# A change to a kernel

A Trainium2 kernel in raw Bass. Each change is traced through the code before it is run; then its result is given, and at the end why.

## The inputs

From the reference program:

~~~python
D_MODEL = 1024
BATCH = 1
SEQ = 512
DEPTH = 2
DEC_BATCH = 8
DEC_SEQ = 16
PAST_LEN = 256
CHUNK = 64
HEAD_DIM = 64
N_MLSTM_HEADS = 4
N_ATT_HEADS = 8
N_POOL_GROUPS = 4
POOL_GROUP_DIM = 64
POOL_WINDOWS = (2, 4, 8, 16)
POOL_HIST = 15
D_MLSTM = N_MLSTM_HEADS * HEAD_DIM
D_ATT = N_ATT_HEADS * HEAD_DIM
D_POOL = N_POOL_GROUPS * POOL_GROUP_DIM
D_MIX = D_MLSTM + D_ATT + D_POOL
N_IDX_HEADS = 4
D_IDX = 64
TOPK_MAX = 256
IDX_QBLK = 32
N_BUCKETS = 32
MAX_DISTANCE = 128
D_FF = 2816
N_EXPERTS = 8
TOP_K = 2
D_FF_EXPERT = 1408
N_DENSE = (DEPTH + 1) // 2
N_MOE = DEPTH // 2
D_IN = 4 * D_MLSTM + 2 * N_MLSTM_HEADS + 3 * D_ATT + N_IDX_HEADS * D_IDX + D_IDX + N_IDX_HEADS + D_POOL
FORGET_BIAS = 3.0
EPS = 1e-6
kernel_name = 'hybrid_streaming_mlstm_dsa_pool_step'
_drawn_inputs = setup_inputs
def setup_inputs(seed: int = 0) -> dict:
    key = jax.random.key(seed)
    keys = list(jax.random.split(key, 40))
    counter = [0]
    def nrm(shape, scale=1.0):
        k = keys[counter[0]]
        counter[0] += 1
        return jax.random.normal(k, shape, jnp.float32) * scale
    D = D_MODEL
    inputs = {
        'x_prompt': nrm((BATCH, SEQ, D)),
        'x_sample': nrm((DEC_BATCH, DEC_SEQ, D)),
        'c_prompt': nrm((BATCH, D)),
        'c_sample': nrm((DEC_BATCH, D)),
        'cache_k': nrm((DEPTH, DEC_BATCH, PAST_LEN, N_ATT_HEADS, HEAD_DIM)),
        'cache_v': nrm((DEPTH, DEC_BATCH, PAST_LEN, N_ATT_HEADS, HEAD_DIM)),
        'cache_kidx': nrm((DEPTH, DEC_BATCH, PAST_LEN, D_IDX)),
        'state_C': nrm((DEPTH, DEC_BATCH, N_MLSTM_HEADS, HEAD_DIM, HEAD_DIM), 0.5),
        'state_n': nrm((DEPTH, DEC_BATCH, N_MLSTM_HEADS, HEAD_DIM)),
        'state_m': nrm((DEPTH, DEC_BATCH, N_MLSTM_HEADS)),
        'state_pool': nrm((DEPTH, DEC_BATCH, POOL_HIST, D_POOL)),
        'rel_bias': nrm((N_BUCKETS, N_ATT_HEADS), 0.5),
        'norm_g': 1.0 + nrm((DEPTH, 2, D), 0.02),
        'w_ada': nrm((DEPTH, D, 6 * D), 0.5 * D ** -0.5),
        'b_ada': nrm((DEPTH, 6 * D), 0.02),
        'w_in': nrm((DEPTH, D, D_IN), D ** -0.5),
        'b_gates': jnp.concatenate([nrm((DEPTH, N_MLSTM_HEADS), 0.1),
                                    FORGET_BIAS + nrm((DEPTH, N_MLSTM_HEADS), 0.1)], axis=-1),
        'w_pool': nrm((DEPTH, N_POOL_GROUPS, POOL_GROUP_DIM, POOL_GROUP_DIM), POOL_GROUP_DIM ** -0.5),
        'pool_scale': 1.0 + nrm((DEPTH, D_POOL), 0.02),
        'w_out': nrm((DEPTH, D_MIX, D), D_MIX ** -0.5),
        'w1': nrm((N_DENSE, D, D_FF), D ** -0.5),
        'w3': nrm((N_DENSE, D, D_FF), D ** -0.5),
        'w2': nrm((N_DENSE, D_FF, D), D_FF ** -0.5),
        'w_router': nrm((N_MOE, D, N_EXPERTS), D ** -0.5),
        'b_router': nrm((N_MOE, N_EXPERTS), 0.01),
        'we1': nrm((N_MOE, N_EXPERTS, D, D_FF_EXPERT), D ** -0.5),
        'we3': nrm((N_MOE, N_EXPERTS, D, D_FF_EXPERT), D ** -0.5),
        'we2': nrm((N_MOE, N_EXPERTS, D_FF_EXPERT, D), D_FF_EXPERT ** -0.5),
        'final_g': 1.0 + nrm((D,), 0.02),
    }
    return inputs
def setup_inputs(seed=0):
    import zlib
    import numpy as np
    out = dict(_drawn_inputs(seed))
    spreads = {}
    factors = {'pool_scale': 4.941, 'b_router': 5.067, 'final_g': 2.933}
    for name, (base, spread) in spreads.items():
        noise = np.random.default_rng([zlib.crc32(name.encode()), seed]).standard_normal(out[name].shape)
        drawn = base * np.exp(spread * noise) if base else spread * noise
        out[name] = __import__('jax').numpy.asarray(drawn.astype(out[name].dtype))
    for name, factor in factors.items():
        out[name] = (out[name] * factor).astype(out[name].dtype)
    return out
~~~

## The kernel

This version passes the check below. Parts that the changes do not touch are left out, as marked.

~~~python
import math
from contextlib import ExitStack
import numpy as np
import concourse.bass as bass
from concourse import mybir
P = 128
D = 1024
KD = D // P
TP = 512
NB, TS = 8, 16
T = TP + NB * TS
NT = T // P
NTP = TP // P
DEPTH = 2
PAST = 256
NH, HD = 8, 64
# ... lines 17 to 20 left out
KEYS_S = PAST + TS
SEL_P = min(256, TP // 4)
SEL_S = min(256, KEYS_S // 4)
# ... lines 24 to 29 stand in the diff
MARK = -3e38
SCALE = HD ** -0.5
NBUK = 32
NREL = 640
# ... lines 34 to 36 left out
NSLOT = 4
SLOT = 2816
Z_CHUNKS = ["mq", "mk", "mo", "mv", "iq", "ik", "aq0", "aq1", "ak0", "ak1", "av0", "av1", "pu"]
OUT_CHUNKS = 4
W2_CHUNKS = [2, 2, 2, 1, 1]
EXPERT_CHUNKS = NF + len(W2_CHUNKS)
# ... lines 43 to 50 left out
def shape_constants():
# ... lines 52 to 56 left out
    c["causal"] = np.stack([caus, np.where(own, caus, NEG)], 1).astype(np.float32)
    c["batch_of"] = (p[:, None] // TS == np.arange(NB)).astype(np.float32)
    c["batch_row"] = np.broadcast_to((p[None, :] // TS == np.arange(NB)[:, None]).reshape(1, -1),
# ... lines 60 to 66 stand in the diff
    c["restart"] = np.broadcast_to(rst, (MH, PADS)).copy()
    rel = np.arange(NREL) - (TP - 1)
    half, exact = NBUK // 2, NBUK // 4
    n = np.abs(rel)
# ... lines 71 to 85 left out
class Tally:
    def __init__(self):
        self.count, self.step, self.i, self.start = {}, {}, None, {}
    def add(self, name, n=1):
        self.count[name] = self.count.get(name, 0) + n
# ... lines 91 to 93 left out
        if self.i is None or name not in self.step:
            return c
        return self.i * self.step[name] + (c - self.first * self.step[name])
    def enter(self, i, steps, first=0):
        self.i, self.step, self.first = i, steps, first
        self.start = dict(self.count)
    def leave(self, trips):
        for name, c in self.count.items():
            used = c - self.start.get(name, 0)
            assert used == self.step.get(name, 0), (name, used, self.step.get(name))
            self.count[name] = c + used * (trips - 1)
        self.i = None
def z_units():
    out, b = [], 0
    for q, chunk in enumerate(Z_CHUNKS):
# ... lines 109 to 116 left out
            b += 2
        if chunk == "ik":
            for t in range(NT):
# ... lines 120 to 126 stand in the diff
    AX = mybir.AxisListType.X
    ctx = ExitStack()
    with ctx:
        def sb(name, shape):
            return ctx.enter_context(nc.sbuf_tensor(name, shape, F32))
        def sem(name):
            return ctx.enter_context(nc.semaphore(name))
        def along(ap, axis, n):
            u = ap.unsqueeze(axis)
            s = list(u.shape)
            s[axis] = n
            return u.broadcast_to(s)
        XT = sb("residual_t", [P, KD, T])
        HT = sb("hidden_t", [P, KD, T])
        MIX = sb("mix_t", [P, KD, T])
        WR = sb("weight_ring", [P, NSLOT, SLOT])
        MOD = sb("modulation_t", [P, DEPTH, 6 * KD, 1 + NB])
        VEC = sb("vectors_t", [P, 2 * P])
        ident = sb("ident", [P, P])
        ones = sb("ones", [P, P])
# ... lines 147 to 157 left out
        REG = sb("region", [P, 16400])
        TMP = sb("scratch", [P, 4750])
        V_ADA, V_NORM, V_FIN, V_POOL = 0, DEPTH * 6 * KD, P, P + KD
        def carver(t):
            at = [0]
            def carve(*shape, parts=P):
                n = int(np.prod(shape))
                v = t[0:parts, at[0]:at[0] + n]
                at[0] += n
                assert at[0] <= t.shape[1], at[0]
                names = "abcd"[:len(shape)]
                if len(shape) > 1:
                    v = v.rearrange(f"p ({' '.join(names)}) -> p {' '.join(names)}",
                                    **{k: s for k, s in zip(names[1:], shape[1:])})
                return v
            return carve
# ... lines 174 to 178 left out
        MQ, MK = r(2, T), r(2, T)
        IQ, IK = r(2, T), r(T)
        AV = r(NT, NH * HD)
        MVA = r(NT, MH, HD + 1)
        MO = r(NT, MH * HD)
# ... lines 184 to 190 stand in the diff
        CT9 = r(KD, 1 + NB)
        restart = carver(MIX[:, 0:2, :].rearrange("p k t -> p (k t)"))(PADS, parts=MH)
        batch_row = carver(SEL[:, :])(NB, P)
        h = carver(HTf)
# ... lines 195 to 227 left out
        KOUT, KIO, PUO = h(2, NH * HD), h(NT, HD), h(2, 2 * P)
        g = carver(TMP)
        RS, NT2, NTS = g(T), g(2, T), g(P)
# ... lines 231 to 239 stand in the diff
        stage_done = sem("stage_done")
        act_link, dve_link = sem("act_link"), sem("dve_link")
        weights_in = [sem(f"weights_in{s}") for s in range(NSLOT)]
        weights_used = sem("weights_used")
        x_in, consts_in, bias_out, bias_in = sem("x_in"), sem("consts_in"), sem("bias_out"), sem("bias_in")
        silu_c_ready, bias_row_ready = sem("silu_c_ready"), sem("bias_row_ready")
        squares_ready, root_ready = sem("squares_ready"), sem("root_ready")
        scaled_ready, modulated = sem("scaled_ready"), sem("modulated")
        state_in, state_out = sem("state_in"), sem("state_out")
        forget_abs_ready, softplus_ready = sem("forget_abs_ready"), sem("softplus_ready")
        exponents_ready, gates_ready, decay_rows_ready = sem("exponents_ready"), sem("gates_ready"), sem("decay_rows_ready")
        tokens_ready = sem("tokens_ready")
        masked_q_ready = sem("masked_q_ready")
        intra_logs_ready = sem("intra_logs_ready")
        max_rows_ready, decays_log_ready, decays_ready = sem("max_rows_ready"), sem("decays_log_ready"), sem("decays_ready")
        pool_rows_ready = sem("pool_rows_ready")
        intra_ready, key_weights_ready, h_ready, state_ready = sem("intra_ready"), sem("key_weights_ready"), sem("h_ready"), sem("state_ready")
        kidx_in, kidx_t_ready = sem("kidx_in"), sem("kidx_t_ready")
        relu_ready, relu_used = sem("relu_ready"), sem("relu_used")
        bias_head_in = [sem("bias_head_in0"), sem("bias_head_in1")]
        bias_head_used = sem("bias_head_used")
        logits_ready, exp_ready, probs_ready, pv_done = sem("logits_ready"), sem("exp_ready"), sem("probs_ready"), sem("pv_done")
        q_blocks_ready = sem("q_blocks_ready")
        kv_in = [sem("kv_in0"), sem("kv_in1")]
        kv_t_done, k_t_ready = sem("kv_t_done"), sem("k_t_ready")
# ... lines 265 to 272 stand in the diff
        UNITS = z_units()
        STATE_INS = 16 * 6
        STATE_OUTS = 2 * 16 * 3
        tiles = lambda t: slice(t * P, (t + 1) * P)
        SAMPLE = slice(TP, T)
# ... lines 278 to 282 left out
        ctx.enter_context(nc.allow_non_contiguous_dma(reason="a few rows of gate biases and states"))
        block = ctx.enter_context(nc.Block())
        @block.sync
        def _(sp):
            n = Tally()
            slots = Tally()
            def chunk(parts):
                q = slots.count.get("q", 0)
                slots.count["q"] = q + 1
                before = n.add("weights_used") - NSLOT
                if q >= NSLOT:
                    sp.wait_ge(weights_used, before)
                for dst, src in parts(WR[:, q % NSLOT, :]):
                    sp.dma_start(dst, src).then_inc(weights_in[q % NSLOT], 16)
            def rows(w):
                return w.rearrange("(k p) n -> p k n", p=P)
            def cols(w, spans):
                total = sum(s[1] for s in spans)
                def parts(slot):
# ... lines 302 to 308 left out
            sp.dma_start(XIN[:, 0:NTP, :], a["x_prompt"].rearrange("a (t p) d -> p (a t) d", p=P)).then_inc(x_in, 16)
            sp.dma_start(XIN[:, NTP, :], a["x_sample"].rearrange("b t d -> (b t) d")).then_inc(x_in, 16)
            for l in range(DEPTH):
                w = a["w_ada"][l, :, :].rearrange("(k p) (m n) -> m p k n", p=P, n=D)
                first = 0
                if l == 0:
                    first = 1
                    for part in range(4):
                        chunk(cols(w[0, :, :, :], [(256 * part, 256)]))
                with sp.Fori(first, 6) as i:
                    n.enter(i, {"weights_used": 4}, first)
                    q0 = slots.count.get("q", 0)
# ... lines 321 to 325 left out
            for l in range(DEPTH):
# ... lines 327 to 332 left out
                             "ik": [(C_IK, HD), (C_IK, HD), (C_MI, 8), (C_IW, 4)]}[name]
                    chunk(cols(w, spans))
# ... lines 335 to 341 stand in the diff
                    if l % 2 == 0:
                        w1, w3 = (a[x][l // 2, :, :].rearrange("(k p) (e n) -> e p k n", p=P, e=2) for x in ("w1", "w3"))
                        w2 = a["w2"][l // 2, :, :].rearrange("(e k p) n -> e p k n", p=P, e=2)
# ... lines 345 to 351 stand in the diff
                            return [(view[:, :, 0, :], w1[:, :, tiles(f)]), (view[:, :, 1, :], w3[:, :, tiles(f)])]
                        chunk(up)
                    at = 0
# ... lines 355 to 362 stand in the diff
                for dst, src in pairs:
                    pool.dma_start(dst, src).then_inc(s, 16)
            def after(stage):
                pool.wait_ge(stage_done, 3 * (STAGES.index(stage) + 1))
            load(consts_in,
# ... lines 368 to 371 left out
                 (ROWS[0:V_NORM, 0, :], a["b_ada"].rearrange("l (k p) -> (l k) p", p=P)),
                 (ROWS[V_NORM:P, 0, :], a["norm_g"].rearrange("l i (k p) -> (l i k) p", p=P)),
# ... lines 374 to 379 stand in the diff
            for hd in range(NH):
                load(bias_in, (BS[hd * TS:(hd + 1) * TS, :],
                               bass.AP(bias_rows.tensor, hd * P * NREL + TP - 1 - PAST, [[NREL - 1, TS], [1, KEYS_S]])))
            for l in range(DEPTH):
# ... lines 384 to 427 left out
                for t in range(NT):
                    pool.wait_ge(k_rows_ready, l * NT + t + 1)
                    dst = (o["new_k_prompt"][l, 0, tiles(t), :, :].rearrange("t h d -> t (h d)") if t < NTP
# ... lines 431 to 437 left out
                for b in range(NB):
                    load(tok_out, (o["new_pool_sample"][l, b, :, :], PUO[(b + 1) * TS - HIST:(b + 1) * TS, 1, :]))
                if l % 2:
                    after(f"norm2_{l}")
# ... lines 442 to 448 stand in the diff
                    dst = (o["y_prompt"][0, tiles(t), half * TP:(half + 1) * TP] if t < NTP
                           else o["y_sample"].rearrange("b t d -> (b t) d")[:, half * TP:(half + 1) * TP])
                    load(y_out[(2 * t + half) % 4], (dst, YO[:, (2 * t + half) % 4, :]))
# ... lines 452 to 456 left out
                pool.wait_ge(k_rows_out[s], 16 * K_ROWS[s] * DEPTH)
        @block.tensor
# ... lines 459 to 464 stand in the diff
            def take(s, inc=1):
                wait(s, n.add(s.name, inc))
            def claim(*banks):
                for b in banks:
                    if holder[b]:
# ... lines 470 to 476 stand in the diff
                    holder[b] = done
                return done
            def mm(out, lhsT, rhs, first, last):
                return nc.tensor.matmul(out, lhsT, rhs, start=first, stop=last)
            def tr(out, in_):
                k = in_.shape[0]
                return nc.tensor.transpose(out, in_, ident[0:k, 0:k])
            def free_weights(ins):
                if release[0]:
                    ins.then_inc(weights_used, 1)
                    release[0] = False
            def arrived(q, dmas=1):
                take(weights_in[q % NSLOT], 16 * dmas)
            def stage(name):
                pe.drain().then_inc(stage_done, 1)
# ... lines 492 to 498 stand in the diff
            for k in range(KD):
                b = 2 * (k % 4)
# ... lines 501 to 511 left out
            wait(silu_c_ready, 1)
# ... lines 513 to 563 left out
            for l in range(DEPTH):
# ... lines 565 to 684 left out
                unit = 0
# ... lines 686 to 818 left out
                q += OUT_CHUNKS
                pe.drain().then_inc(weights_used, 1)
                release[0] = False
# ... lines 822 to 845 stand in the diff
                        arrivals[weights_in[(q + j) % NSLOT].name] += 32 if j < NF else 16
                    n.enter(i, {"act_drained": NF, "dve_drained": NF + KD, "ffn_act_ready": NF, **arrivals})
                    loop_starts()
# ... lines 849 to 899 left out
        def _(act):
            n = Tally()
            def take(s, inc=1):
                act.wait_ge(s, n.add(s.name, inc))
            def func(out, in_, f, **kw):
                return nc.scalar.activation(out, in_, f, **kw)
            def copy(out, in_):
                return func(out, in_, ACT.Copy)
            def drained(ins):
                ins.then_inc(act_drained, 1)
            def link(ins):
                ins.then_inc(act_link, 1)
                take(act_link)
            def also(s):
                act.drain().then_inc(s, 1)
            def stage(name):
                act.drain().then_inc(stage_done, 1)
                act.wait_ge(stage_done, 3 * (STAGES.index(name) + 1))
# ... lines 918 to 947 left out
            for l in range(DEPTH):
# ... lines 949 to 951 left out
                for kind, chunk, name, part, banks, who in UNITS:
# ... lines 953 to 956 left out
                    if kind == "f":
                        dst = {"mq": MQ[:, part, 0:TP], "mk": MK[:, part, 0:TP], "iq": IQ[:, part, 0:TP], "ik": IK[:, 0:TP],
# ... lines 959 to 1001 left out
                unit = 0
# ... lines 1003 to 1056 left out
                for half in range(2):
                    at = slice(half * HD, (half + 1) * HD)
                    scale = lambda k: VEC[at, V_POOL + 2 * l + k:V_POOL + 2 * l + k + 1]
                    for k in range(2):
                        take(for_act)
                        drained(func(MIX[at, 6 + k, 0:TP], PS[at, 1 + 2 * half + k, :], ACT.Identity, scale=scale(k)))
                    take(for_act)
                    func(MIX[at, 6, SAMPLE], PS[at, 5 + half, 0:P], ACT.Identity, scale=scale(0))
                    drained(func(MIX[at, 7, SAMPLE], PS[at, 5 + half, P:2 * P], ACT.Identity, scale=scale(1)))
# ... lines 1066 to 1073 left out
                stage(f"out{l}")
                for s in range(2):
                    act.wait_ge(k_rows_out[s], 16 * K_ROWS[s] * (l + 1))
# ... lines 1077 to 1094 stand in the diff
                        take(for_act)
                        take(silu_used)
                        func(SG[:, f % 2, 0:TP], PS[:, 4 * (f % 2), :], ACT.Silu)
                        drained(func(SG[:, f % 2, SAMPLE], PS[:, 4 * (f % 2) + 1, 0:P], ACT.Silu))
# ... lines 1099 to 1111 left out
        def _(dve):
            n = Tally()
            v = nc.vector
            def take(s, inc=1):
                dve.wait_ge(s, n.add(s.name, inc))
            def link(ins):
                ins.then_inc(dve_link, 1)
                take(dve_link)
            def drained(ins, then_read=False):
                ins.then_inc(dve_drained, 1)
                k = n.add("dve_drained")
                if then_read:
                    dve.wait_ge(dve_drained, k)
            def also(s):
                dve.drain().then_inc(s, 1)
            def stage(name):
                dve.drain().then_inc(stage_done, 1)
                dve.wait_ge(stage_done, 3 * (STAGES.index(name) + 1))
            def copy(out, in_):
                return v.tensor_copy(out, in_)
            def tt(out, x, y, op):
                return v.tensor_tensor(out, x, y, op)
            def stt(out, x, s, y, op0, op1):
                return v.scalar_tensor_tensor(out=out, in0=x, scalar=s, in1=y, op0=op0, op1=op1)
# ... lines 1136 to 1175 left out
            for l in range(DEPTH):
# ... lines 1177 to 1181 left out
                for kind, chunk, name, part, banks, who in UNITS:
# ... lines 1183 to 1186 left out
                    if kind == "f":
# ... lines 1188 to 1190 left out
                        dst = {"mq": MQ[:, part, SAMPLE], "mk": MK[:, part, SAMPLE], "iq": IQ[:, part, SAMPLE], "ik": IK[:, SAMPLE],
# ... lines 1192 to 1306 left out
                unit = 0
                for t in (1, 2, 3, NTP):
# ... lines 1309 to 1321 left out
                    count = SEL_P if t < NTP else SEL_S
# ... lines 1323 to 1413 left out
                drained(copy(KIO[:, :, :], PS[:, 2, 0:NT * HD].rearrange("p (t d) -> p t d", t=NT)))
# ... lines 1415 to 1430 left out
                for s in range(2):
                    dve.wait_ge(k_rows_out[s], 16 * K_ROWS[s] * (l + 1))
# ... lines 1433 to 1439 stand in the diff
                    drained(tt(RLG[:, :, 0:NE], PS[:, 0, 0:NT * NE].rearrange("p (t e) -> p t e", t=NT),
                               along(BRB[:, :], 1, NT), ALU.add), True)
                    for t in range(NT):
                        ins = v.max(TT8[:, t, :], RLG[:, t, 0:NE])
                    link(ins)
                    tt(E2[:, :], TT8[:, :, 1], TT8[:, :, 0], ALU.subtract).then_inc(pair_diff_ready, 1)
# ... lines 1446 to 1450 left out
                    for t in range(NT):
                        ins = v.match_replace(RM2[:, t, :], RU8[:, t, :], RM1[:, t, :], MARK)
                    link(ins)
# ... lines 1454 to 1469 stand in the diff
                with dve.Fori(0, trips) as i:
                    n.enter(i, {"banks_for_dve": NF + KD, "dve_drained": NF + KD, "silu_ready": NF, "ffn_act_ready": NF})
                    for f in range(NF):
                        b = 4 * (f % 2) + 2
# ... lines 1474 to 1482 stand in the diff
                    for m in range(KD):
                        b = 2 * (m % 4)
                        take(for_dve)
                        tt(MIX[:, m, 0:TP], MIX[:, m, 0:TP], PS[:, b, :], ALU.add)
                        drained(tt(MIX[:, m, SAMPLE], MIX[:, m, SAMPLE], PS[:, b + 1, 0:P], ALU.add))
# ... lines 1488 to 1502 left out
def kernel(**inputs):
# ... lines 1504 to 1509 left out
    for name in _INS:
        x = _np.ascontiguousarray(inputs[name])
        arrays[f"in_{name}"] = x
# ... lines 1513 to 1522 stand in the diff
~~~

## The check

Each version is built for the chip and then run in the instruction-level simulator with its race detector on. The run must end, and the outputs must be finite and agree with the reference within bounds. A version can fail by a data race, a semaphore race, a deadlock, NaN or inf, wrong values, a read of memory that it has not written, or a refusal by the build. The simulator fills memory that was never written with NaN and refuses most reads of bytes that still belong to an earlier tile.

## Change 1, to the kernel above

~~~diff
--- before.py
+++ after.py
@@ -24,6 +24,9 @@
 FE = 1408
 NF = FE // P
 NE = 8
+PASS = 256
+MAX_PASSES = NE + 2 * T // PASS
+NW = PASS // P
 EPS = 1e-6
 NEG = -1e30
 INADM = -2e38
@@ -60,7 +63,10 @@
                                      (P, NB * P)).astype(np.float32).reshape(P, NB, P).copy()
     c["spread"] = (own_spread()).astype(np.float32)
     c["delta4"] = np.broadcast_to(np.eye(MH)[:, :, None], (MH, MH, P)).astype(np.float32).copy()
-    c["sel8"] = np.broadcast_to(np.eye(NE)[:, :, None], (NE, NE, P)).astype(np.float32).copy()
+    c["before"] = (p[:, None] < p[None, :]).astype(np.float32)
+    c["pass_numbers"] = np.arange(16, dtype=np.float32)[None, :]
+    c["token_ids"] = (p[:, None] + P * np.arange(NT)[None, :]).astype(np.float32)
+    c["no_tokens"] = np.zeros((MAX_PASSES * PASS, 1), np.int32)
     rst = np.ones(PADS, np.float32)
     rst[0:TP:P] = 0
     rst[TP::TS + 1] = 0
@@ -120,7 +126,8 @@
                 out.append(("t", q, "small", t, (b % 8,), "dve"))
                 b += 1
     return out
-def build(nc, a, c, o, bias_rows):
+def build(nc, a, c, o, d):
+    bias_rows = d["bias_rows"]
     F32 = mybir.dt.float32
     ACT = mybir.ActivationFunctionType
     ALU = mybir.AluOpType
@@ -184,7 +191,11 @@
         PUP, PUS = r(2, HIST + TP), r(2, NB, HIST + TS)
         SM = r(NT, 12)
         r = carver(REG)
-        ACTT, CB, SG = r(NF, T), r(NE, T), r(2, T)
+        ACTT, SG = r(NF, T), r(2, T)
+        r = carver(REG)
+        GR, XG, ACTM, YB, SGM, HRB = r(NW, D), r(KD, PASS), r(NF, PASS), r(NW, D), r(2, PASS), r(NT, D)
+        r = carver(REG)
+        YA, YC = r(2, D), r(2, D)
         r = carver(REG)
         XIN, CIN, ROWS = r(NT, D), r(D, parts=1 + NB), r(2, P)
         BROW, BUK, RBT = r(NH, NREL), r(NREL, parts=NBUK), r(NH, parts=NBUK)
@@ -231,9 +242,17 @@
         g = carver(TMP)
         RLG, RM1, RM2, RMK = g(NT, 16), g(NT, 16), g(NT, 16), g(NT, 8)
         TT8, RT8, RU8, E2, GA, GB = g(NT, 8), g(NT, 8), g(NT, 8), g(NT), g(NT), g(NT)
-        COMB, BRB, WRT, COMBT, SEL8 = g(NT, NE), g(NE), g(KD, NE), g(T, parts=NE), g(NE, P, parts=NE)
+        BRB, WRT, BEFORE, PNUM, TOKF = g(NE), g(KD, NE), g(P), g(16, parts=1), g(NT)
+        MS, SLOT_OF, S1F, S2F = g(NT, NE), g(NT, NE), g(NT), g(NT)
+        CNT, NPASS, CUM, OFF, ETAB = g(NE), g(NE), g(NE), g(NE), g(16, NE, parts=1)
+        ETABF, CMB = g(16, parts=1), g(4, P)
         g = carver(TMP)
         YO = g(4, TP)
+        I32 = mybir.dt.int32
+        SLOT1, SLOT2, TOKI = (ctx.enter_context(nc.sbuf_tensor(x, [P, NT], I32)) for x in ("slot1", "slot2", "token_ids"))
+        PASSES = ctx.enter_context(nc.sbuf_tensor("passes", [1, 32], I32))
+        IDX = ctx.enter_context(nc.sbuf_tensor("pass_tokens", [P, NW], I32))
+        NOTE = ctx.enter_context(nc.sbuf_tensor("wait_carriers", [P, 2], F32))
         PS = ctx.enter_context(nc.psum_tensor("banks", [P, 8, 512], F32))
         for_act, for_dve = sem("banks_for_act"), sem("banks_for_dve")
         act_drained, dve_drained = sem("act_drained"), sem("dve_drained")
@@ -265,8 +284,16 @@
         pool_in, pooled_ready = sem("pool_in"), sem("pooled_ready")
         k_rows_ready, tok_out = sem("k_rows_ready"), sem("tok_out")
         k_rows_out = [sem("k_rows_out0"), sem("k_rows_out1")]
-        router_in, pair_diff_ready, pair_exp_ready, comb_ready = sem("router_in"), sem("pair_diff_ready"), sem("pair_exp_ready"), sem("comb_ready")
+        router_in, pair_diff_ready, pair_exp_ready = sem("router_in"), sem("pair_diff_ready"), sem("pair_exp_ready")
         silu_ready, silu_used, ffn_act_ready = sem("silu_ready"), sem("silu_used"), sem("ffn_act_ready")
+        slots_clear, slots_out, h_rows_ready, h_rows_out = sem("slots_clear"), sem("slots_out"), sem("h_rows_ready"), sem("h_rows_out")
+        masks_ready, slots_ready = sem("masks_ready"), sem("slots_ready")
+        moe_for_act, moe_for_dve = sem("moe_banks_for_act"), sem("moe_banks_for_dve")
+        moe_act_drained, moe_dve_drained = sem("moe_act_drained"), sem("moe_dve_drained")
+        pass_tokens_in, gathered_in, gathered_used = sem("pass_tokens_in"), sem("gathered_in"), sem("gathered_used")
+        moe_y_ready, moe_y_out = sem("moe_y_ready"), sem("moe_y_out")
+        pair_in = [sem("pair_in0"), sem("pair_in1")]
+        first_scaled, pair_summed, pair_used = sem("first_scaled"), sem("pair_summed"), sem("pair_used")
         y_rows_ready = sem("y_rows_ready")
         y_out = [sem(f"y_out{s}") for s in range(4)]
         K_ROWS = (3, 2)
@@ -335,7 +362,11 @@
                 w = rows(a["w_out"][l, :, :])
                 for part in range(OUT_CHUNKS):
                     chunk(cols(w, [(256 * part, 256)]))
-                trips = 2 if l % 2 == 0 else NE
+                if l % 2:
+                    sp.wait_ge(slots_ready, l // 2 + 1)
+                    trips = sp.value_load(PASSES[0:1, 0:1], min_val=NE, max_val=MAX_PASSES)
+                else:
+                    trips = 2
                 with sp.Fori(0, trips) as i:
                     n.enter(i, {"weights_used": EXPERT_CHUNKS})
                     q0 = slots.count["q"]
@@ -345,7 +376,8 @@
                     else:
                         w1, w3, w2 = (a[x][l // 2, :, :, :].rearrange("e (k p) n -> e p k n", p=P)
                                       for x in ("we1", "we3", "we2"))
-                    w1, w3, w2 = (x[bass.ds(i, 1), :, :, :].rearrange("e p k n -> p (e k) n") for x in (w1, w3, w2))
+                    e = sp.value_load(PASSES[0:1, bass.ds(i + 1, 1)], min_val=0, max_val=NE - 1) if l % 2 else i
+                    w1, w3, w2 = (x[bass.ds(e, 1), :, :, :].rearrange("e p k n -> p (e k) n") for x in (w1, w3, w2))
                     for f in range(NF):
                         def up(slot, f=f):
                             view = slot[:, 0:KD * 2 * P].rearrange("p (k w n) -> p k w n", w=2, n=P)
@@ -355,8 +387,8 @@
                     for blocks in W2_CHUNKS:
                         chunk(cols(w2, [(at, blocks * P)]))
                         at += blocks * P
-                    slots.count["q"] = q0 + EXPERT_CHUNKS * trips
-                    n.leave(trips)
+                    slots.count["q"] = q0 + EXPERT_CHUNKS * 2
+                    n.leave(2)
         @block.gpsimd
         def _(pool):
             def load(s, *pairs):
@@ -374,6 +406,7 @@
                  (ROWS[0:KD, 1, :], a["final_g"].rearrange("(k p) -> k p", p=P)),
                  (ROWS[KD:KD + 2 * DEPTH, 1, :], a["pool_scale"].rearrange("l (k p) -> (l k) p", p=P)),
                  (BUK[:, :], c["bucket"]), (RBT[:, :], a["rel_bias"]))
+            load(slots_clear, (d["token_of_slot"], c["no_tokens"]))
             pool.wait_ge(bias_row_ready, 1)
             load(bias_out, (bias_rows.rearrange("h p i -> p h i"), BROW[:, :, :]))
             pool.wait_ge(bias_out, 16)
@@ -442,7 +475,41 @@
                     load(router_in,
                          (WRT[:, :, :], a["w_router"][l // 2, :, :].rearrange("(k p) e -> p k e", p=P)),
                          (BRB[:, :], a["b_router"][l // 2:l // 2 + 1, :].broadcast_to([P, NE])),
-                         (SEL8[:, :, :], c["sel8"]))
+                         (BEFORE[:, :], c["before"]), (PNUM[:, :], c["pass_numbers"]), (TOKF[:, :], c["token_ids"]))
+                    for t in range(NT):
+                        pool.wait_ge(h_rows_ready, t + 1)
+                        load(h_rows_out, (d["h_rows"][tiles(t), :], HRB[:, t, :]))
+                    pool.wait_ge(slots_clear, 16)
+                    pool.wait_ge(slots_ready, 1)
+                    for t in range(NT):
+                        for slot in (SLOT1, SLOT2):
+                            pool.indirect_dma_start(
+                                d["token_of_slot"], bass.IndirectOffsetOnAxis(ap=slot[:, t:t + 1], axis=0),
+                                TOKI[:, t:t + 1], None, bounds_check=MAX_PASSES * PASS - 1).then_inc(slots_out, 16)
+                    pool.wait_ge(slots_out, 16 * 2 * NT)
+                    pool.wait_ge(h_rows_out, 16 * NT)
+                    passes = pool.value_load(PASSES[0:1, 0:1], min_val=NE, max_val=MAX_PASSES)
+                    by_slot = d["token_of_slot"].rearrange("(i s p) o -> i p (s o)", s=NW, p=P)
+                    with pool.Fori(0, passes) as i:
+                        pool.wait_ge(gathered_used, i * 2 + 1)
+                        pool.dma_start(IDX[:, :], by_slot[bass.ds(i, 1), :, :].rearrange("i p s -> p (i s)"))\
+                            .then_inc(pass_tokens_in, 16)
+                        pool.wait_ge(pass_tokens_in, i * 16 + 16)
+                        nc.gpsimd.tensor_tensor(NOTE[:, 0:1], TOKF[:, 0:1], TOKF[:, 0:1], ALU.add).then_inc(gathered_used, 1)
+                        for part in range(NW):
+                            pool.indirect_dma_start(
+                                GR[:, part, :], None, d["h_rows"],
+                                bass.IndirectOffsetOnAxis(ap=IDX[:, part:part + 1], axis=0),
+                                bounds_check=T - 1).then_inc(gathered_in, 16)
+                    after(f"ffn{l}")
+                    for t in range(NT):
+                        if t >= 2:
+                            pool.wait_ge(pair_used, t - 1)
+                        for dst, slot in ((YA, SLOT1), (YC, SLOT2)):
+                            pool.indirect_dma_start(
+                                dst[:, t % 2, :], None, d["y_rows"],
+                                bass.IndirectOffsetOnAxis(ap=slot[:, t:t + 1], axis=0),
+                                bounds_check=MAX_PASSES * PASS - 1).then_inc(pair_in[t % 2], 16)
             for t in range(NT):
                 for half in range(2):
                     pool.wait_ge(y_rows_ready, 2 * t + half + 1)
@@ -459,6 +526,7 @@
         def _(pe):
             n = Tally()
             holder = [None] * 8
+            signals = {"act": (for_act, act_drained), "dve": (for_dve, dve_drained)}
             release = [False]
             def wait(s, value):
                 pe.wait_ge(s, value)
@@ -470,7 +538,7 @@
                         wait(*holder[b])
                         holder[b] = None
             def hand(ins, who, *banks):
-                ready, drained = (for_act, act_drained) if who == "act" else (for_dve, dve_drained)
+                ready, drained = signals[who]
                 ins.then_inc(ready, 1)
                 done = (drained, n.add(drained.name))
                 for b in banks:
@@ -492,7 +560,7 @@
                 wait(stage_done, 3 * (STAGES.index(name) + 1))
             def loop_starts():
                 holder[:] = [None] * 8
-                for s in (act_drained, dve_drained):
+                for _, s in signals.values():
                     wait(s, n.value(s.name))
             wait(consts_in, 16 * CONST_LOADS)
             wait(x_in, 32)
@@ -822,24 +890,100 @@
                 stage(f"out{l}")
                 norm(f"norm2_{l}")
                 if l % 2:
-                    take(router_in, 48)
-                    claim(0)
                     for t in range(NT):
+                        for half in range(2):
+                            b = 4 + (2 * t + half) % 4
+                            claim(b)
+                            for k in range(4):
+                                ins = tr(PS[:, b, tiles(k)], HT[:, 4 * half + k, tiles(t)])
+                            hand(ins, "act", b)
+                        if t == 0:
+                            take(router_in, 80)
+                            claim(0)
+                            for u in range(NT):
+                                for k in range(KD):
+                                    ins = mm(PS[:, 0, u * NE:(u + 1) * NE], HT[:, k, tiles(u)], WRT[:, k, :],
+                                             k == 0, k == KD - 1)
+                            hand(ins, "dve", 0)
+                    take(masks_ready)
+                    claim(1)
+                    for t in range(NT):
+                        out = PS[:, 1, t * NE:(t + 1) * NE]
+                        for u in range(t):
+                            mm(out, ones[:, :], MS[:, u, :], u == 0, False)
+                        mm(out, BEFORE[:, :], MS[:, t, :], t == 0, True)
+                    for u in range(NT):
+                        ins = mm(PS[:, 1, 64:64 + NE], ones[:, :], MS[:, u, :], u == 0, u == NT - 1)
+                    hand(ins, "dve", 1)
+                stage(f"route{l}")
+                if l % 2:
+                    signals.update(act=(moe_for_act, moe_act_drained), dve=(moe_for_dve, moe_dve_drained))
+                    holder[:] = [None] * 8
+                    passes = pe.value_load(PASSES[0:1, 0:1], min_val=NE, max_val=MAX_PASSES)
+                    with pe.Fori(0, passes) as i:
+                        arrivals = {w.name: 0 for w in weights_in}
+                        for j in range(EXPERT_CHUNKS):
+                            arrivals[weights_in[(q + j) % NSLOT].name] += 32 if j < NF else 16
+                        n.enter(i, {"moe_act_drained": 1 + NF + 2 * len(W2_CHUNKS), "moe_dve_drained": 1 + NF,
+                                    "ffn_act_ready": NF, "gathered_in": 16 * NW, **arrivals})
+                        take(gathered_in, 16 * NW)
                         for k in range(KD):
-                            ins = mm(PS[:, 0, t * NE:(t + 1) * NE], HT[:, k, tiles(t)], WRT[:, k, :], k == 0, k == KD - 1)
-                    hand(ins, "dve", 0)
-                    take(comb_ready)
-                    claim(1, 2)
+                            for part in range(NW):
+                                ins = tr(PS[:, k // 2, (k % 2) * PASS + part * P:(k % 2) * PASS + (part + 1) * P],
+                                         GR[:, part, tiles(k)])
+                            if k == 3:
+                                first = hand(ins, "act", 0, 1)
+                        second = hand(ins, "dve", 2, 3)
+                        pe.drain().then_inc(gathered_used, 1)
+                        wait(*first)
+                        wait(*second)
+                        for f in range(NF):
+                            arrived(q + f, 2)
+                            Wf = WR[:, (q + f) % NSLOT, 0:KD * 2 * P].rearrange("p (k w n) -> p k w n", w=2, n=P)
+                            for which, who in ((0, "act"), (1, "dve")):
+                                b = (2 * f + which) % 8
+                                claim(b)
+                                for k in range(KD):
+                                    ins = mm(PS[:, b, 0:PASS], Wf[:, k, which, :], XG[:, k, :], k == 0, k == KD - 1)
+                                    if k == 0 and which == 0:
+                                        free_weights(ins)
+                                hand(ins, who, b)
+                            release[0] = True
+                        unit = 2 * NF
+                        for j, blocks in enumerate(W2_CHUNKS):
+                            arrived(q + NF + j)
+                            Wf = WR[:, (q + NF + j) % NSLOT, 0:NF * blocks * P].rearrange("p (f n) -> p f n", n=blocks * P)
+                            for part in range(NW):
+                                b = unit % 8
+                                unit += 1
+                                claim(b)
+                                for f in range(NF):
+                                    if j == 0 and part == 0:
+                                        take(ffn_act_ready)
+                                    ins = mm(PS[:, b, 0:blocks * P], ACTM[:, f, tiles(part)], Wf[:, f, :],
+                                             f == 0, f == NF - 1)
+                                    if f == 0 and part == 0:
+                                        free_weights(ins)
+                                hand(ins, "act", b)
+                            release[0] = True
+                        pe.drain().then_inc(weights_used, 1)
+                        release[0] = False
+                        loop_starts()
+                        n.leave(2)
+                    signals.update(act=(for_act, act_drained), dve=(for_dve, dve_drained))
+                    stage(f"ffn{l}")
                     for t in range(NT):
-                        ins = tr(PS[0:NE, 1 + t // NTP, (t % NTP) * P:(t % NTP + 1) * P], COMB[:, t, :])
-                    wait(*hand(ins, "act", 1, 2))
-                    for e in range(NE):
-                        b = 2 * (e % 4)
-                        claim(b, b + 1)
-                        mm(PS[:, b, :], SEL8[:, e, :], COMBT[:, 0:TP], True, True)
-                        hand(mm(PS[:, b + 1, 0:P], SEL8[:, e, :], COMBT[:, SAMPLE], True, True), "act", b, b + 1)
-                stage(f"route{l}")
-                trips = NE if l % 2 else 2
+                        take(pair_summed)
+                        for half in range(2):
+                            b = 2 * (t % 2) + half
+                            claim(b)
+                            for k in range(4):
+                                ins = tr(PS[:, b, tiles(k)], YA[:, t % 2, tiles(4 * half + k)])
+                            hand(ins, "dve", b)
+                        pe.drain().then_inc(pair_used, 1)
+                    stage(f"resid{l}")
+                    continue
+                trips = 2
                 with pe.Fori(0, trips) as i:
                     arrivals = {w.name: 0 for w in weights_in}
                     for j in range(EXPERT_CHUNKS):
@@ -1077,18 +1221,50 @@
                 act.wait_ge(tok_out, 16 * TOK_OUTS * (l + 1))
                 norm(f"norm2_{l}", lambda k: mod(l, 4, k)[:, 0:1], lambda k: mod(l, 3, k)[:, 0:1])
                 if l % 2:
+                    for t in range(NT):
+                        for half in range(2):
+                            take(for_act)
+                            drained(copy(HRB[:, t, half * TP:(half + 1) * TP], PS[:, 4 + (2 * t + half) % 4, :]))
+                        also(h_rows_ready)
                     take(pair_diff_ready)
                     func(E2[:, :], E2[:, :], ACT.Exp).then_inc(pair_exp_ready, 1)
-                    take(for_act)
-                    copy(COMBT[:, 0:TP], PS[0:NE, 1, :])
-                    drained(copy(COMBT[:, SAMPLE], PS[0:NE, 2, 0:P]))
-                    for e in range(NE):
-                        b = 2 * (e % 4)
-                        take(for_act)
-                        copy(CB[:, e, 0:TP], PS[:, b, :])
-                        drained(copy(CB[:, e, SAMPLE], PS[:, b + 1, 0:P]))
+                    act.drain().then_inc(moe_y_out, 16)
                 stage(f"route{l}")
-                trips = NE if l % 2 else 2
+                if l % 2:
+                    passes = act.value_load(PASSES[0:1, 0:1], min_val=NE, max_val=MAX_PASSES)
+                    y_of = d["y_rows"].rearrange("(i s p) n -> i p s n", s=NW, p=P)
+                    with act.Fori(0, passes) as i:
+                        n.enter(i, {"moe_banks_for_act": 1 + NF + NW * len(W2_CHUNKS), "silu_used": NF})
+                        take(moe_for_act)
+                        copy(XG[:, 0:2, :].rearrange("p k t -> p (k t)"), PS[:, 0, :])
+                        copy(XG[:, 2:4, :].rearrange("p k t -> p (k t)"), PS[:, 1, :]).then_inc(moe_act_drained, 1)
+                        for f in range(NF):
+                            take(moe_for_act)
+                            take(silu_used)
+                            func(SGM[:, f % 2, :], PS[:, 2 * f % 8, 0:PASS], ACT.Silu).then_inc(moe_act_drained, 1)
+                            also(silu_ready)
+                        act.wait_ge(moe_y_out, i * 16 + 16)
+                        unit, at = 2 * NF, 0
+                        for blocks in W2_CHUNKS:
+                            for part in range(NW):
+                                take(moe_for_act)
+                                copy(YB[:, part, at:at + blocks * P], PS[:, unit % 8, 0:blocks * P]).then_inc(moe_act_drained, 1)
+                                unit += 1
+                            at += blocks * P
+                        also(moe_y_ready)
+                        act.wait_ge(moe_y_ready, i + 1)
+                        act.dma_start(y_of[bass.ds(i, 1), :, :, :].rearrange("i p s n -> p (i s) n"), YB[:, :, :])\
+                            .then_inc(moe_y_out, 16)
+                        n.leave(2)
+                    act.wait_ge(moe_y_out, passes * 16 + 16)
+                    copy(NOTE[:, 1:2], TOKF[:, 0:1])
+                    stage(f"ffn{l}")
+                    for t in range(NT):
+                        take(pair_in[t % 2], 32)
+                        func(YA[:, t % 2, :], YA[:, t % 2, :], ACT.Identity, scale=GA[:, t:t + 1]).then_inc(first_scaled, 1)
+                    stage(f"resid{l}")
+                    continue
+                trips = 2
                 with act.Fori(0, trips) as i:
                     n.enter(i, {"banks_for_act": NF, "silu_used": NF})
                     for f in range(NF):
@@ -1433,7 +1609,7 @@
                 dve.wait_ge(tok_out, 16 * TOK_OUTS * (l + 1))
                 norm(f"norm2_{l}", lambda k: mod(l, 4, k)[:, 1:], lambda k: mod(l, 3, k)[:, 1:])
                 if l % 2:
-                    dve.wait_ge(router_in, 48 * (l // 2 + 1))
+                    dve.wait_ge(router_in, 80 * (l // 2 + 1))
                     for x in (RLG, RT8, RU8):
                         link(v.memset(x[:, :, :], MARK))
                     take(for_dve)
@@ -1454,16 +1630,73 @@
                     v.tensor_scalar(RMK[:, :, :], RM2[:, :, 0:NE], MARK, None, ALU.is_equal)
                     link(v.tensor_scalar(RM2[:, :, NE:], RM1[:, :, 0:NE], MARK, None, ALU.is_equal))
                     take(pair_exp_ready)
-                    tt(RMK[:, :, :], RMK[:, :, :], RM2[:, :, NE:], ALU.subtract)
+                    link(tt(RMK[:, :, :], RMK[:, :, :], RM2[:, :, NE:], ALU.subtract))
+                    tt(MS[:, :, :], RMK[:, :, :], RM2[:, :, NE:], ALU.add).then_inc(masks_ready, 1)
                     link(v.tensor_scalar(GA[:, :], E2[:, :], 1.0, None, ALU.add))
                     link(v.reciprocal(GA[:, :], GA[:, :]))
                     link(tt(GB[:, :], GA[:, :], E2[:, :], ALU.mult))
-                    tt(COMB[:, :, :], RM2[:, :, NE:], along(GA[:, :], 2, NE), ALU.mult)
-                    link(tt(RMK[:, :, :], RMK[:, :, :], along(GB[:, :], 2, NE), ALU.mult))
-                    tt(COMB[:, :, :], COMB[:, :, :], RMK[:, :, :], ALU.add).then_inc(comb_ready, 1)
-                v.memset(MIX[:, :, :], 0.0)
+                    take(for_dve)
+                    copy(SLOT_OF[:, :, :], PS[:, 1, 0:NT * NE].rearrange("p (t e) -> p t e", t=NT))
+                    drained(copy(CNT[:, :], PS[:, 1, 64:64 + NE]), True)
+                    link(v.tensor_scalar(NPASS[:, :], CNT[:, :], float(PASS), 1.0, ALU.is_gt, ALU.add))
+                    link(v.tensor_scalar(CNT[:, :], CNT[:, :], float(2 * PASS), None, ALU.is_gt))
+                    link(tt(NPASS[:, :], NPASS[:, :], CNT[:, :], ALU.add))
+                    link(v.tensor_tensor_scan(CUM[:, :], ones[:, 0:NE], NPASS[:, :], 0.0, ALU.mult, ALU.add))
+                    link(tt(OFF[:, :], CUM[:, :], NPASS[:, :], ALU.subtract))
+                    link(v.tensor_scalar(OFF[:, :], OFF[:, :], float(PASS), None, ALU.mult))
+                    link(tt(SLOT_OF[:, :, :], SLOT_OF[:, :, :], along(OFF[:, :], 1, NT), ALU.add))
+                    tt(RM1[:, :, 0:NE], SLOT_OF[:, :, :], RM2[:, :, NE:], ALU.mult)
+                    link(tt(RM1[:, :, NE:], SLOT_OF[:, :, :], RMK[:, :, :], ALU.mult))
+                    v.reduce_sum(S1F[:, :], RM1[:, :, 0:NE], AX)
+                    v.reduce_sum(S2F[:, :], RM1[:, :, NE:], AX)
+                    link(tt(ETAB[:, :, :], along(CUM[0:1, :], 1, 16), along(PNUM[:, :], 2, NE), ALU.is_le))
+                    link(v.reduce_sum(ETABF[:, :], ETAB[:, :, :], AX))
+                    link(v.tensor_scalar(ETABF[:, :], ETABF[:, :], float(NE - 1), None, ALU.min))
+                    copy(PASSES[:, 0:1], CUM[0:1, NE - 1:NE])
+                    copy(PASSES[:, 1:17], ETABF[:, :])
+                    copy(SLOT1[:, :], S1F[:, :])
+                    copy(SLOT2[:, :], S2F[:, :])
+                    copy(TOKI[:, :], TOKF[:, :])
+                    also(slots_ready)
+                    v.memset(CMB[:, 0, 0:1], 0.0).then_inc(gathered_used, 1)
+                else:
+                    v.memset(MIX[:, :, :], 0.0)
                 stage(f"route{l}")
-                trips = NE if l % 2 else 2
+                if l % 2:
+                    passes = dve.value_load(PASSES[0:1, 0:1], min_val=NE, max_val=MAX_PASSES)
+                    with dve.Fori(0, passes) as i:
+                        n.enter(i, {"moe_banks_for_dve": 1 + NF, "silu_ready": NF})
+                        take(moe_for_dve)
+                        copy(XG[:, 4:6, :].rearrange("p k t -> p (k t)"), PS[:, 2, :])
+                        copy(XG[:, 6:8, :].rearrange("p k t -> p (k t)"), PS[:, 3, :]).then_inc(moe_dve_drained, 1)
+                        for f in range(NF):
+                            take(silu_ready)
+                            take(moe_for_dve)
+                            tt(ACTM[:, f, :], SGM[:, f % 2, :], PS[:, (2 * f + 1) % 8, 0:PASS], ALU.mult).then_inc(moe_dve_drained, 1)
+                            also(ffn_act_ready)
+                            also(silu_used)
+                        n.leave(2)
+                    stage(f"ffn{l}")
+                    for t in range(NT):
+                        take(pair_in[t % 2], 32)
+                        take(first_scaled)
+                        stt(YA[:, t % 2, :], YC[:, t % 2, :], GB[:, t:t + 1], YA[:, t % 2, :], ALU.mult, ALU.add)\
+                            .then_inc(pair_summed, 1)
+                        for half in range(2):
+                            ks = slice(4 * half, 4 * half + 4)
+                            take(for_dve)
+                            src = PS[:, 2 * (t % 2) + half, :].rearrange("p (k t) -> p k t", k=4)
+                            gates = MOD[:, l, 5 * KD + 4 * half:5 * KD + 4 * half + 4, :]
+                            if t < NTP:
+                                ins = tt(CMB[:, :, :], src, gates[:, :, 0:1].broadcast_to([P, 4, P]), ALU.mult)
+                            else:
+                                ins = tt(CMB[:, :, :].rearrange("p k (b t) -> p k b t", t=TS),
+                                         src.rearrange("p k (b t) -> p k b t", t=TS), along(gates[:, :, 1:], 3, TS), ALU.mult)
+                            drained(ins, True)
+                            link(tt(XT[:, ks, tiles(t)], XT[:, ks, tiles(t)], CMB[:, :, :], ALU.add))
+                    stage(f"resid{l}")
+                    continue
+                trips = 2
                 if l == 0:
                     v.memset(NTS[:, 0:1], 0.0).then_inc(silu_used, 1)
                     v.memset(NTS[:, 1:2], 0.0).then_inc(silu_used, 1)
@@ -1474,9 +1707,7 @@
                         take(silu_ready)
                         take(for_dve)
                         tt(ACTT[:, f, 0:TP], SG[:, f % 2, 0:TP], PS[:, b, :], ALU.mult)
-                        drained(tt(ACTT[:, f, SAMPLE], SG[:, f % 2, SAMPLE], PS[:, b + 1, 0:P], ALU.mult), bool(l % 2))
-                        if l % 2:
-                            tt(ACTT[:, f, :], ACTT[:, f, :], CB[:, bass.ds(i, 1), :].rearrange("p e t -> p (e t)"), ALU.mult)
+                        drained(tt(ACTT[:, f, SAMPLE], SG[:, f % 2, SAMPLE], PS[:, b + 1, 0:P], ALU.mult))
                         also(ffn_act_ready)
                         n.add("ffn_act_ready")
                         also(silu_used)
@@ -1513,10 +1744,13 @@
         a[name] = nc.dram_tensor(f"in_{name}", x.shape, _mybir.dt.from_np(x.dtype), kind="ExternalInput").ap()
     for name, x in shape_constants().items():
         arrays[f"const_{name}"] = x
-        c[name] = nc.dram_tensor(f"const_{name}", x.shape, _mybir.dt.float32, kind="ExternalInput").ap()
+        c[name] = nc.dram_tensor(f"const_{name}", x.shape, _mybir.dt.from_np(x.dtype), kind="ExternalInput").ap()
     for name, shape in _OUTS:
         o[name] = nc.dram_tensor(f"out_{name}", shape, _mybir.dt.float32, kind="ExternalOutput").ap()
-    bias_rows = nc.dram_tensor("bias_rows", (NH, P, NREL), _mybir.dt.float32, kind="Internal").ap()
-    build(nc, a, c, o, bias_rows)
+    f32, i32 = _mybir.dt.float32, _mybir.dt.int32
+    d = {name: nc.dram_tensor(name, shape, dt, kind="Internal").ap() for name, shape, dt in (
+        ("bias_rows", (NH, P, NREL), f32), ("h_rows", (T, D), f32), ("y_rows", (MAX_PASSES * PASS, D), f32),
+        ("token_of_slot", (MAX_PASSES * PASS, 1), i32))}
+    build(nc, a, c, o, d)
     r = _run(nc, [arrays], core_ids=[0])
     return tuple(r.results[0][f"out_{name}"] for name, _ in _OUTS)
~~~

### Trace

1. Inventory, in diff order.
- Constants: `PASS`=256, `MAX_PASSES`=8+1280//256=13, `NW`=2. `sel8` is replaced by `before`, `pass_numbers`, `token_ids` and int32 `no_tokens`.
- `build` takes `d`. REG gets carvings `GR, XG, ACTM, YB, SGM, HRB` and `YA, YC`; TMP is recarved; `SLOT1, SLOT2, TOKI, PASSES, IDX, NOTE` are new.
- About twenty semaphores are added; `comb_ready` goes.
- SP: runtime trip count and expert number.
- Pool: h rows to DRAM, scatter, gather loop, pair gathers.
- PE, ACT, DVE: h rows, ranks, a loop over passes, combination, then `continue`.
- Host: four internal DRAM tensors.

2. Space. The REG pass carving is 2048+2048+2816+2048+512+5120 = 14592 of 16400. TMP: 280 through RMK, 415 through GB, 636 through TOKF, 726 through S2F, 886 through ETAB, then 16+512 = 1414 of 4750. The new SBUF tensors take some 200 bytes. The whole SBUF total cannot be formed, since lines 147 to 157 are left out; the growth is small.

3. Are the ranks right? PE computes `mm(out, BEFORE, MS[:, t, :], t == 0, True)`, which gives out[m] = the sum over k<m. Earlier tiles arrive through `ones`. For t=0 the BEFORE matmul starts the group; for t=4, u=0 starts it and BEFORE closes it. The groups share bank 1 in disjoint columns (0:40 and 64:72) and run one after another. A later start clears only written-bits, not finished data, as the Trainium skill states on its PSUM page. The counts are exact small integers.

4. Slots and passes. NPASS = 1+(c>256)+(c>512), enough for c≤640 (768 slots). Each extra pass needs more than 256 pairs of its expert, so at most 5 extras exist and 13 is a true bound. CUM is a running sum and OFF=(CUM-NPASS)*256. With NPASS = [1,2,...], CUM = [1,3,...]. Pass 0 counts no CUM≤0, so expert 0; pass 1 gives 1 and pass 2 gives 1. Pass 12 reads `PASSES[0:1, 13]`, inside 1:17. ETAB operands are both [1,16,8].

5. DVE read-after-write: which lines lack a wait? `link(tt(RMK...))` precedes MS. CNT is drained with True before NPASS. SLOT_OF is linked before both RM1 products, and the second product is linked before the sums. S1F and S2F are followed by linked instructions before `copy(SLOT1...)`. The first scalar op on CNT is linked before CNT is overwritten. `also(slots_ready)` drains all five int copies, so SP and Pool read finished PASSES. PE, ACT and DVE load it after stage `route1`.

6. Router phase. `take(router_in, 80)` matches five DMAs. Transposes at t=0 use banks 4,5, t=1 uses 6,7, t=2 again 4,5 after claim. ACT copies from `4 + (2 * t + half) % 4`, the same bank. ACT's exp waits for `pair_diff_ready`, which needs only the router result. DVE increments `masks_ready` before it waits for bank 1. No cycle. HRB does not overlap GR, so its outgoing DMAs are safe too; Pool waits `h_rows_out` 80 before gathering.

7. Scatter. `slots_clear` 16 is waited first. Ten scatters write distinct rows, because each pair has its own slot; `slots_out` is waited at the full 160. Could unordered scatters count as races? Real addresses differ; a detector taking the whole tensor could object, and nothing printed decides that. Unfilled slots hold token 0, so the gather reads valid rows.

8. Gather loop. DVE primes `gathered_used` to 1. Pass 0 waits 1; Pool's add and PE's drain make it 3; pass 1 waits 3; pass 7 waits 15; pass 12 waits 25. Each value needs all increments, so it is unambiguous. Pool's add reads TOKF with no wait on `router_in`; `slots_ready` follows DVE's wait for 80, which orders it. IDX is rewritten only after the gathers landed, through `gathered_in`, PE, then `gathered_used`.

9. PE counts per pass: ACT drains 1+11+10=22 and DVE 12, as declared; `gathered_in` 32; `ffn_act_ready` 11. ACT declares 1+11+10 bank waits, DVE 12. Each `leave` assertion balances. Before the loop the `moe_*` counts are 0. The final `loop_starts()` waits 22(i+1) and 12(i+1) before the next transposes reuse banks 0 to 3.

10. Banks: k=0..3 fill banks 0,1 and k=4..7 fill 2,3. ACT copies PS 0,1 to XG 0:4 and DVE PS 2,3 to XG 4:8; PE waits both. The up part uses 2f%8 and 2f%8+1, f=10 giving 4,5. Down starts at unit 22, bank 6, on both sides. Claims cover every reuse.

11. SGM parity: NF is odd, so f=10 and the next pass's f=0 share slot 0, while a credit of two only proves f=9 done. Is that a race? ACT first takes `moe_for_act`, which PE hands after taking all eleven `ffn_act_ready`, each after DVE's drain. It is ordered.

12. Weights. Sixteen chunks per pass, 16%4=0, so slot numbers repeat. PE frees 15 through next-chunk matmuls and one by drain. SP waits count minus 4 from i*16. `leave(2)` misstates the final count, but layer 1 is the last and no later chunk follows. SP's new wait for `slots_ready` comes after the w_out chunks were issued, and the router needs no ring slot. The w2 chunk of 2 blocks is 11*256=2816, the slot size.

13. Outgoing Y. ACT primes `moe_y_out` with `act.drain().then_inc(moe_y_out, 16)`; pass i waits 16i+16, meaning the previous store landed, and the end waits 16*passes+16, the exact total. `moe_y_ready` makes the DMA wait for finished copies. The Trainium skill's DMA rules say a DMA semaphore must be 0 at first DMA use, and its overview has compute semaphores step by 1. This one stands at 16, by an engine step of 16. The wait arithmetic is still sound; whether the builder objects is not shown. This remains a real doubt.

14. Combination. Stage `ffn1` follows ACT's final wait, so y_rows is complete. t=0,1 gather freely; t=2 waits `pair_used` 1 and t=4 waits 3, after PE finished t-2 with the same half. YC was read by the `stt` before `pair_summed`. Slot-0 waits go 32, 64, 96. YA and YC overlay GR and XG, whose users ended before the stage. Sample gates become [P,4,8,16], matching CMB's split. CMB is waited before the XT add; banks 0 to 3 are claimed through `dve_drained`, back in `signals`.

15. Stage names: `resid1` must be in STAGES, on left-out lines, as must layer 0's use of it. The removed MIX memset concerns only layer 1, whose new path no longer reads MIX for the residual. The removed `comb_ready` has no remaining printed waiter. DRAM view `(i s p) o -> i p (s o)` merges a unit dimension; its addresses, i*256+s*128+p, match both the slot numbers and `y_of`.

16. Weighing. Counts, banks, orders and values close. Residual risks are the primed DMA semaphore, the detector's view of scatters, and left-out STAGES. The riskiest new access is the refill of GR and IDX in each pass, closed by `pool.wait_ge(gathered_used, i * 2 + 1)` together with PE's drain. The forecast is a pass.

Verdict before the run: it passes the check (chance of passing: 72 in 100).

### Result

The version failed with a data race.

~~~text
RaceCondition: Single-core race (core 0)
WRITE(scratch) without proper synchronization with prior op READ(scratch) which is Pool instruction #226, but this WRITE is only synchronized with Pool instructions through #221.
Prior Instruction I-819 :  PL TensorTensor wait:S[pass_tokens_in]>=R[Pool_tmp_816] out=[dt.float32@wait_carriers_set:[[2, 128], [1, 1]]] in=[dt.float32@scratch_set+631:[[4750, 128], [1, 1]], dt.float32@scratch_set+631:[[4750, 128], [1, 1]]] op=AluOpType.add  update:S[gathered_used]++1
Current Instruction I-7951 : ACT Activation out=[dt.float32@scratch_set+512:[[4750, 128], [1, 128]]] in=[dt.float32@banks_set+512:[[4096, 128], [1, 128]], dt.float32@eps_set:[[1, 128], [1, 1]], 0.0009765625, 0] func=ActivationFunctionType.Sqrt  update:S[act_drained]++1
~~~

## Trying a fix

ACT's Sqrt, I-7951, writes scratch columns 512 to 639, the sample part of `RS` (the norm's own lines are left out; likely the final norm). Pool's add, I-819 and #226, reads column 631, which is `TOKF[:, 0:1]`: 415+8+64+128+16 = 631. ACT is ordered only through Pool #221. The add increments `gathered_used`, which only Pool waits for, in the next pass at `i * 2 + 1`. After the last pass nothing waits for it, and neither the later gathers nor `after(f"ffn{l}")` proves that it completed. The changed line `nc.gpsimd.tensor_tensor(NOTE[:, 0:1], TOKF[:, 0:1], TOKF[:, 0:1], ALU.add)` set this off. Its value is unused, so the repair takes away the scratch read; a memset still carries wait and increment. A wait after the loop would cure it less directly. ACT's copy of `TOKF` is drained by its stage.

~~~diff
--- before.py
+++ after.py
@@ -496,5 +496,5 @@
                             .then_inc(pass_tokens_in, 16)
                         pool.wait_ge(pass_tokens_in, i * 16 + 16)
-                        nc.gpsimd.tensor_tensor(NOTE[:, 0:1], TOKF[:, 0:1], TOKF[:, 0:1], ALU.add).then_inc(gathered_used, 1)
+                        nc.gpsimd.memset(NOTE[:, 0:1], 0.0).then_inc(gathered_used, 1)
                         for part in range(NW):
                             pool.indirect_dma_start(
~~~

The memset touches only `NOTE[:, 0:1]`, which nobody reads and no other engine writes, so no Pool compute read of scratch remains in the pass loop. Each memset follows the previous one through `gathered_used`, and the counts 1, 3, 5 stay as they were. No space is added. The failing write is late in the program, so most of the new path has already run under the detector. Remaining risks are a later scratch access and the final comparison of values. Chance of passing: 86 in 100.

The patched version passed the check.

The pass confirms that Pool's read of scratch was the fault the check met. It does not show how many passes other inputs would run, and the patched version was not run on a chip. The patch cures the fault by removing the read. It adds no order, gives up no overlap and keeps the whole change. The last memset still has no waiter, but no printed line touches its column afterwards.

## Why change 1 failed

A Pool instruction's completion gates what waits on its semaphore, as the Trainium skill's GPSIMD page states; here nothing waits for the last add's increment, and `stage` joins only PE, ACT and DVE. Before the change, no printed Pool compute instruction read scratch.

On a chip a late read could only put a wrong number in `NOTE[:, 0:1]`, which no printed line reads. The increment does not depend on the value. Only the checker objects.

The trace in hindsight. Step 8 went wrong. It wrote "Pool's add reads TOKF with no wait on `router_in`; `slots_ready` follows DVE's wait for 80, which orders it", which settles who wrote `TOKF` before the read but not who overwrites it after. It also took "Each value needs all increments" as covering the loop, though its own figures show the gap. With 13 passes the last wait is 25 and the semaphore ends at 27. Step 16's "Counts, banks, orders and values close" is false for the same reason.

Step 2 had computed `TOKF` up to column 636 without asking what else occupies those columns. The printed `RS, NT2, NTS = g(T), g(2, T), g(P)` shows the overlap.

The doubts in steps 7 and 13 were no faults to the check. The patched version keeps the scatters and the primed `moe_y_out`.

To carry over. When an added instruction reads a buffer carved from shared scratch, even a dummy that only carries a wait, find the next writer of those columns in every carving and the wait that covers the last loop trip's read. A later DMA from the same Pool queue does not supply that order.
